# Transformer block: two feed-forward layers around gated linear and top-k attention

A Trainium2 kernel in Tile, and a series of changes to it. Each change is traced through the code, then its result is given.

The kernel runs one block on 1024 tokens of width 1024: a feed-forward layer, a mixer that joins gated linear attention with top-k sparse attention, and a second feed-forward layer, with layer norms between them. Most large matmuls use pairs of float32r tiles, a rounded high part made by ScalarE and a remainder made by VectorE. The feed-forward layers replace eight quadrant products by seven, and `down` accumulates each of these over 11 index steps in PSUM while `pieces` loads the residual into the `acc` tiles. The four PSUM banks beside `ps_pj` and `ps_tp` pass from pool to pool as phases end. Data dependencies (except between two TensorE instructions, which get queue order only) and slot releases are tracked by Tile and become semaphore waits; `in_order` and `behind` add scheduling edges without semaphores.

## The inputs

The reference program's inputs, by name, type and shape:

~~~text
x: float32 [1, 1024, 1024]
w_in: float32 [1, 1024, 3672]
w_gla_a2: float32 [1, 16, 256]
b_gla_a: float32 [1, 256]
gla_norm_g: float32 [1, 128]
w_out: float32 [1, 1024, 1024]
ffn1_w_gu: float32 [1, 1024, 5632]
ffn1_w_down: float32 [1, 2816, 1024]
ffn2_w_gu: float32 [1, 1024, 5632]
ffn2_w_down: float32 [1, 2816, 1024]
ln1_g: float32 [1, 1024]
ln1_b: float32 [1, 1024]
ln2_g: float32 [1, 1024]
ln2_b: float32 [1, 1024]
ln3_g: float32 [1, 1024]
ln3_b: float32 [1, 1024]
~~~

## The kernel

This version passes the check below. Parts that the changes do not touch are left out, as marked.

~~~python
from contextlib import ExitStack, contextmanager
import concourse.bass as bass
import concourse.tile as tile
from concourse import mybir
from concourse.masks import make_identity
F32 = mybir.dt.float32
F32R = mybir.dt.float32r
BF16 = mybir.dt.bfloat16
F16 = mybir.dt.float16
I32 = mybir.dt.int32
U8 = mybir.dt.uint8
AF = mybir.ActivationFunctionType
ALU = mybir.AluOpType
PSUM = bass.MemoryType.PSUM
DRAM = bass.MemoryType.DRAM
P = 128
T = 1024
D = 1024
KD = D // P
FF = 2816
NF = FF // P
NB = T // P
HT = T // 2
HP = P // 2
TOPK = 256
ALPHA = 2.0**0.25
LN_EPS = 1e-5
RMS_EPS = 1e-6
NEG = -3.0e38
DROP = -(2.0**100)
RING = 6
C_GQ, C_GK, C_GV, C_GG, C_GA = 0, 256, 512, 1024, 1536
C_DQ, C_DK, C_DV, C_IQ, C_IK, C_END = 1552, 2064, 2576, 3088, 3600, 3672
R_IW, R_GA = 64, 96
PIECES = {0: (4, 5, 6, 7), 1: (1, 4, 7), 2: (1, 4, 7), 3: (1, 4, 7), 4: (1, 4, 7)}
class Weights:
    def __init__(self, tc, pool):
        self.nc = tc.nc
        self.pool = pool
        self.descs = []
        self.made = []
        self.spare = ()
        self.more = None
        self.turn = 0
    def add(self, view, loads, clear=False):
        self.descs.append((view, loads, clear))
        return len(self.descs) - 1
    def need(self, first, last, ring=RING):
        top = min(first + ring - 1, len(self.descs) - 1)
        assert last <= top
        while len(self.made) <= top:
            self._make(len(self.made))
    def _make(self, i):
# ... lines 54 to 67 left out
        self.made.append((view(hi), view(lo)))
    def get(self, i):
        return self.made[i]
    def raw(self, name):
        self.turn += 1
        pool = self.more if self.more and self.turn % 2 else self.pool
        return pool.tile([P, 1024], F32, tag="raw", name=name, bufs=2)
    def pair(self, name):
        return [
            self.pool.tile([P, 1024], F32R, tag=t, name=f"{t}{name}", bufs=RING) for t in ("whi", "wlo")
        ]
    def split(self, dst, src):
        hi, lo = dst
        self.nc.scalar.activation(hi, src, AF.Copy)
        self.nc.vector.tensor_sub(lo, src, hi)
def v_cols(t):
    return t.rearrange("p (k f) -> p k f", k=KD)
def v_rows(t):
    return t.rearrange("p (k f) -> p k f", k=2)
def v_flat(t):
    return t
def whole(v):
    return v
class Block:
    def __init__(self, ctx, tc, aps):
        self.ctx = ctx
        self.tc = tc
        self.nc = tc.nc
        self.a = aps
        nc = self.nc
        E = ctx.enter_context
        self.const = E(tc.tile_pool(name="const", bufs=1))
        self.small = E(tc.tile_pool(name="small", bufs=3))
        self.dram = E(tc.tile_pool(name="dram", bufs=1, space=DRAM))
        self.wpool = E(tc.tile_pool(name="wpool", bufs=1))
        edge = E(tc.tile_pool(name="edge", bufs=1, side="right"))
        edge.tile([P, 96], U8, name="edge")
        self.ps_pj = E(tc.tile_pool(name="ps_pj", bufs=2, space=PSUM))
        self.ps_tp = E(tc.tile_pool(name="ps_tp", bufs=2, space=PSUM))
        self.ident = self.const.tile([P, P], F32, name="ident")
        make_identity(nc, self.ident)
        self.neghalf = self.const.tile([P, 4], F32, name="neghalf")
        nc.gpsimd.memset(self.neghalf, -0.5)
        self.stats = self.const.tile([P, NB, 2, 6], F32, name="stats")
        self.const.tile([P, 96], U8, name="pad")
        self.w = Weights(tc, self.wpool)
        self._ntile = 0
        self.loose = set()
        self.fill = []
        self.begun = []
        self.turn = 0
        self.unit = (self.ps_pj, "pj", 2)
        self.q_tiles = {}
    @contextmanager
    def in_order(self, *engines):
        body = self.nc.cur_bb.bb.instructions
        last = body[-1]
        yield
        body = self.nc.cur_bb.bb.instructions
        start = next(k for k in reversed(range(len(body))) if body[k] is last) + 1
        prev = {}
        for i in body[start:]:
            if i.engine in (engines or (mybir.EngineType.PE,)) and i.name not in self.loose:
                if i.engine in prev:
                    self.tc.add_manual_dep(
                        i,
                        prev[i.engine].name,
                        mybir.DependencyInfo(mybir.DependencyClass.NoSync, mybir.DependencyReason.DATA),
                        reason="in_order",
                    )
                prev[i.engine] = i
    @contextmanager
    def any_order(self):
        last = self.nc.cur_bb.bb.instructions[-1]
        yield
        body = self.nc.cur_bb.bb.instructions
        start = next(k for k in reversed(range(len(body))) if body[k] is last) + 1
        self.loose.update(i.name for i in body[start:])
    @contextmanager
    def behind(self, first, engine):
        last = self.nc.cur_bb.bb.instructions[-1]
        yield
        body = self.nc.cur_bb.bb.instructions
        start = next(k for k in reversed(range(len(body))) if body[k] is last) + 1
        i = next(i for i in body[start:] if i.engine == engine)
        assert first.engine == engine
        self.tc.add_manual_dep(
            i,
            first.name,
            mybir.DependencyInfo(mybir.DependencyClass.NoSync, mybir.DependencyReason.DATA),
            reason="behind",
        )
    def uid(self, s):
        self._ntile += 1
        return f"{s}_{self._ntile}"
    def new_half(self, slot, names=("xh", "xl"), shape=(P, KD, HT), dt=F32R):
        return [
            self.xpool.tile(list(shape), dt, tag=f"{s}{slot}", name=self.uid(s), bufs=1) for s in names
        ]
    def new_xT(self, slots=(0, 1)):
        halves = [self.new_half(i) for i in slots]
        return [[h[j] for h in halves] for j in range(2)]
    def split_T(self, src, b, xT, k0=0, k1=KD, bank=None):
# ... lines 171 to 173 left out
        for g in range(k0, k1, 4):
            pool, tag, n = bank or (self.ps_tp, "tp", 2)
            pt = pool.tile([P, 4, P], F32, tag=tag, name=self.uid("tp"), bufs=n)
# ... lines 177 to 180 left out
    def split_cat(self, c, b, xT):
        self.split_T(c, b, xT, k1=4)
        self.split_dsa(c, b, xT)
    def split_dsa(self, c, b, xT):
        xh, xl = [x[b // 4][:, 4:8, (b % 4) * P : (b % 4) * P + P] for x in xT]
        dsa = c[:, 512:].rearrange("p (k t) -> p k t", k=4)
        self.nc.scalar.activation(xh, dsa, AF.Copy)
        self.nc.vector.tensor_sub(xl, dsa, xh)
    def rsqrt(self, dst, src, n):
        self.nc.gpsimd.tensor_tensor(dst, src, self.neghalf[:, :n], ALU.pow)
    def bcast_row(self, pool, src, name):
        t = pool.tile([P, D], F32, tag=name, name=self.uid(name), bufs=1)
        self.tc.keep_in_program_order(self.nc.sync.dma_start(t, src.to_broadcast([P, D])))
        return t
    def normalize(self, t, st):
        nc = self.nc
        mv = self.small.tile([P, 2], F32, tag="mv", name=self.uid("mv"))
        nc.vector.bn_aggr(mv, st)
        ve = self.small.tile([P, 1], F32, tag="ve", name=self.uid("ve"))
        nc.vector.tensor_scalar(ve, mv[:, 1:2], LN_EPS, None, ALU.add)
        rs = self.small.tile([P, 1], F32, tag="rs", name=self.uid("rs"))
        self.rsqrt(rs, ve, 1)
        nc.vector.tensor_scalar(t, t, mv[:, 0:1], rs, ALU.subtract, ALU.mult)
    def layer_norm(self, t, g_bc, b_bc, st, scale=1.0):
        nc = self.nc
        mv = self.small.tile([P, 2], F32, tag="mv", name=self.uid("mv"))
        nc.vector.bn_aggr(mv, st)
        ve = self.small.tile([P, 1], F32, tag="ve", name=self.uid("ve"))
        nc.vector.tensor_scalar(ve, mv[:, 1:2], LN_EPS / scale**2, None, ALU.add)
        rs = self.small.tile([P, 1], F32, tag="rs", name=self.uid("rs"))
# ... lines 211 to 215 left out
    DOWN = (("A11", "11"), ("A12", "21"), ("S2", "T2"), ("S4", "22"), ("S1", "T1"), ("S3", "T3"), ("A22", "T4"))
    def two_sums(self, hl, first, second):
        for i, name in enumerate((first, second)):
            self.sums[name] = [t[:, 4 * i : 4 * i + 4, :] for t in hl]
    def turn_in(self, src, j, name):
        pt = self.ps_tp.tile([P, 4, P], F32, tag="tp", name=self.uid("tp"))
# ... lines 222 to 229 left out
        self.split_turned(src, j, name)
    def split_turned(self, src, j, name):
        dst = [t[:, :, j * P : (j + 1) * P] for t in self.sums[name]]
        self.w.split(dst, src.rearrange("p (k t) -> p k t", k=4))
    def split_in(self, src, j, name):
        self.w.split([t[:, j, :] for t in self.sums[name]], src)
    def feed(self, b, t):
        names = ("12", "22") if b >= NB // 2 else ("11", "21")
        for i, name in enumerate(names):
            self.turn_in(t[:, i * 512 : i * 512 + 512], b % 4, name)
# ... lines 240 to 265 left out
    def quad_weights(self, r, out):
        G = self.nc.gpsimd
# ... lines 268 to 283 left out
    def product(self, bank, left, right, start=True, stop=True):
        for k in range(4):
            self.step_of(bank, left, right, k, start and k == 0, stop and k == 3)
# ... lines 287 to 296 left out
    def bank(self, ps):
        pool, tag, n = ((ps, "y", 2), (ps, "z", 2), (self.ps_pj, "pj", 2))[self.turn % 3]
        self.turn += 1
        return pool.tile([P, HT], F32, tag=tag, name=self.uid("pq"), bufs=n)
    def c_tile(self, cp, name):
        i = self.made_c % sum(n for _, n in cp)
        self.made_c += 1
        pool, n = cp[0] if i < cp[0][1] else cp[1]
        return pool.tile([P, HT], F32, tag="c", name=self.uid(name), bufs=n)
    def quad(self, a, weights, ps, cp):
        nc = self.nc
        V = nc.vector
        def product(left, right):
            bank = self.bank(ps)
            self.product(bank, a[left], right)
            return bank
        def tile(name):
            return self.c_tile(cp, name)
# ... lines 315 to 333 left out
    def gate_up(self, w_gu, first, fills, ps, cp, h_dram, w_down, t_dram):
        nc = self.nc
        V = nc.vector
        def fill(items):
            assert not self.fill
            self.step = 0
            self.fill = list(items)
        def quad(g, i):
            a = {}
            w = self.quad_weights(self.quad_raw(w_gu, i * FF + 2 * g * P), a)
            next(w)
            return self.quad(a, w, ps, cp)
# ... lines 346 to 392 left out
    def down_sums(self, w_down, t_dram, i):
        nc = self.nc
        G = nc.gpsimd
# ... lines 396 to 408 left out
    def down(self, w_down, h_dram, t_dram, ps, load, after_block, after_all=None, ordered=None, room=None):
        nc = self.nc
        V = nc.vector
# ... lines 412 to 414 left out
        late, split = {}, []
        more = ng - 3 if room else 0
        def prepare(m, i, pool=None):
            name = self.DOWN[m][1]
            if name[0] == "T":
                j, c = {"T1": (0, 0), "T3": (0, 1), "T4": (1, 0), "T2": (1, 1)}[name]
                right = t_dram[i][j]
            else:
                j, c = [int(k) - 1 for k in name]
                f = 2 * i + j
                right = w_down[f * P : (f + 1) * P, :]
            if pool:
                hl = [pool.tile([P, 1024], F32R, tag=k, name=self.uid(k), bufs=more) for k in ("dhi", "dlo")]
                t = hl[1].bitcast(F32)
            else:
                t = self.w.raw(self.uid("rd"))
            nc.sync.dma_start(t[:, :HT], h_dram[i][m])
            nc.sync.dma_start(t[:, HT:], right[:, c * 512 : (c + 1) * 512])
            if not pool:
                hl = self.w.pair(self.uid("d"))
            self.w.split(hl, t)
            split[:] = nc.cur_bb.bb.instructions[-2:]
            return hl
        def upto(n):
            while len(made) < min(n, len(self.DOWN) * ng - more):
                made.append(prepare(*divmod(len(made), ng)))
        def ahead():
            i = ng - more + len(late)
            if i < ng:
                sp, act, dve = mybir.EngineType.SP, mybir.EngineType.Activation, mybir.EngineType.DVE
                first = next(k for k in reversed(nc.cur_bb.bb.instructions) if k.engine == sp)
                with self.in_order(sp), self.behind(first, sp), self.behind(split[0], act), self.behind(split[1], dve):
                    late[i] = prepare(last, i, room)
        def add(bank, r, m, i, cols=slice(0, HT)):
            hl = late[i] if m == last and i in late else made[m * ng + i]
            lh, ll = [x[:, r * P : (r + 1) * P] for x in hl]
            wh, wl = [x[:, HT:][:, cols] for x in hl]
            bank = bank[:, cols]
            for n, (left, right) in enumerate(((lh, wh), (lh, wl), (ll, wh))):
                nc.tensor.matmul(bank, left, right, start=(i == 0 and n == 0), stop=(i == ng - 1 and n == 2))
        def res(c, y):
            V.scalar_tensor_tensor(c, c, 2.0 * ALPHA, y, ALU.mult, ALU.add)
        def inc(c, y):
            V.tensor_add(c, c, y)
        def stat(b, c):
            V.bn_stats(stats[b][:, c, :], acc[b][:, c * 512 : (c + 1) * 512])
        def finish(name, r, p):
# ... lines 462 to 477 left out
            elif name == "A22":
                if room and r == 3:
                    for h, c in enumerate(halves):
                        if h:
                            p = self.ps_pj.tile([P, 512], F32, tag="pj", name=self.uid("pd"), bufs=2)
# ... lines 483 to 512 left out
        quarters = self.small.tile([P, 4, 6], F32, tag="st4", name=self.uid("st4"), bufs=1) if room else None
# ... lines 514 to 517 left out
        for m, (name, _) in enumerate(self.DOWN):
            pools = ((self.ps_tp, "tp"), (self.ps_pj, "pj")) if m % 2 else ((ps, "z"), (ps, "y"))
            out = [pool.tile([P, 512], F32, tag=t, name=self.uid("pd"), bufs=2) for pool, t in pools for _ in range(2)]
# ... lines 521 to 525 left out
            def add_all(bank, cols):
                for i in range(ng):
                    add(bank, 3, last, i, cols)
            if m == last and room:
                pinned.enter_context(self.in_order())
            for turn, grp in enumerate((range(0, 2), *([i] for i in range(2, ends[0])), ends)):
# ... lines 532 to 539 left out
                for r in range(4):
                    for i in grp:
                        if not (room and m == last and r == 3):
                            add(out[r], r, m, i)
                    if grp is ends:
                        finish(name, r, out[r])
                if m == last and turns:
                    after_all(*turns.pop(0), acc)
                if acc is None:
                    acc, u, pieces = load()
                elif grp is not ends and (m < 4 and (turn % 2 if m else turn > 3) if not room else turn in PIECES.get(m, ())):
                    next(pieces)
            pinned.close()
            for r in range(4):
# ... lines 554 to 557 left out
        def cols(c0):
            return w_in[:, c0 : c0 + P].rearrange("(k p) f -> p k f", p=P)
# ... lines 560 to 615 left out
    def proj_feat(self, u, i, xT, m=P):
        return list(self.proj_steps(u, i, xT, m))[-1]
    def proj_steps(self, u, i, xT, m=P):
        nc = self.nc
        xh, xl = xT[0][i], xT[1][i]
        wh, wl = self.w.get(u)
        pt = self.unit_bank("pf")
        for k in range(KD):
# ... lines 624 to 627 left out
    def unit_bank(self, name):
        pool, tag, n = self.unit
        return pool.tile([P, 512], F32, tag=tag, name=self.uid(name), bufs=n)
    def proj_tok(self, u, b, xT):
        return list(self.tok_steps(u, b, xT))[-1]
# ... lines 633 to 643 left out
    def index_parts(self, u, xT, ip, mT, between, later):
        nc = self.nc
        ik_hi = ip[0].tile([P, T], F32R, name="ik_hi")
        ik_lo = ip[0].tile([P, T], F32R, name="ik_lo")
        iq = []
        self.w.need(u["m"], u["iq"][3])
        for i in range(2):
            ts = slice(i * HT, (i + 1) * HT)
            iq.append([ip[i].tile([P, HT], F32R, name=f"iq{i}{h}") for h in range(8)])
# ... lines 653 to 676 left out
    def index_weights(self, mT, wI, half):
        nc = self.nc
        pw = self.ps_tp.tile([P, 4, 32], F32, tag="tp", name=self.uid("pw"))
# ... lines 680 to 685 left out
    def index_scores(self, b, parts, wI, ip, sp, ps, scores):
# ... lines 687 to 689 left out
        sc = scores[b] = sp.tile([P, n], F32, name=f"score{b}")
        w = n if n <= 512 else n // 2
        for c0 in range(0, n, w):
            for h in range(8):
                pt = ps[h % 2].tile([P, 512], F32, tag="ps", name=self.uid("ps"))
# ... lines 695 to 697 left out
                r = ip.tile([P, 512], F32, tag="relu", name=self.uid("relu"), bufs=2)
# ... lines 699 to 709 left out
    def search_keys(self, scores, keep, sp, tp):
        nc = self.nc
        V = nc.vector
        turn = sp.tile([P, 32], I32, name="turn")
# ... lines 714 to 718 left out
        for gi, grp in enumerate(((2, 3, 4, 5), (6,), (7,))):
            s = {"blocks": grp, "act": gi >= 1, "id": gi, "n": (grp[-1] + 1) * P}
            t = keep.tile([P, 3, len(grp)], I32, name=f"search{gi}")
            s.update((k, t[:, j, :]) for j, k in enumerate(("ge", "thr", "cnt")))
            state.append(s)
        def count(s, value):
            count = s["cnt"].bitcast(F32)
            for j, b in enumerate(s["blocks"]):
# ... lines 727 to 729 left out
                if s["act"]:
                    junk = tp.tile([P, 2 * T], BF16, tag="work", name=self.uid("junk"), bufs=1)
                    nc.scalar.activation(junk[:, :n], scores[b], AF.Sign, bias=thr, scale=-1.0, accum_out=cnt)
                else:
                    junk = sp.tile([P, s["n"]], U8, tag=f"junk{s['id']}", name=self.uid("junk"), bufs=1)
# ... lines 735 to 757 left out
    def keep_keys(self, b, score, found, one, big):
        V = self.nc.vector
# ... lines 760 to 765 left out
        upto = self.small.tile([P, 1], F32, tag="mx", name=self.uid("upto"))
        V.tensor_scalar(rest, score, tau, None, ALU.is_le, ALU.add, accum_out=upto)
        V.tensor_scalar(eq, score, tau, -DROP, ALU.is_equal, ALU.mult)
        left = self.small.tile([P, 1], F32, tag="nm", name=self.uid("left"))
# ... lines 770 to 775 left out
    def next_above(self, tau, score, n, big):
        V = self.nc.vector
        drop = big()
        cnt = self.small.tile([P, 1], F32, tag="mx", name=self.uid("na_cnt"))
        V.tensor_scalar(drop[:, :n], score, tau, None, ALU.is_gt, ALU.add, accum_out=cnt)
        V.tensor_scalar(drop[:, :n], score, tau, -NEG, ALU.is_le, ALU.mult)
        low = self.small.tile([P, 1], F32, tag="nm", name=self.uid("na_low"))
# ... lines 783 to 792 left out
        more = self.small.tile([P, 1], I32, tag="more", name=self.uid("na_more"), bufs=1)
        V.tensor_scalar(more, cnt, TOPK - 0.5, None, ALU.is_ge)
        V.copy_predicated(tau, more, low)
    def gla_masks(self, pool):
        nc = self.nc
        V = nc.vector
        col = pool.tile([P, P], I32, name="mcol")
        row = pool.tile([P, P], I32, name="mrow")
# ... lines 801 to 804 left out
        for s in range(6):
            L = 1 << s
            a = pool.tile([P, HP // L, L], I32, tag=f"ma{s % 2}", name=self.uid("ma"), bufs=1)
# ... lines 808 to 810 left out
            masks[L] = self.const.tile([P, HP // L, L], U8, name=f"mask{L}")
            V.tensor_scalar(masks[L], a, 1, None, ALU.is_equal)
        return masks
    def gla_pair(self, p, g, gp, go, sgp, ps, masks, consts, o_dram):
        nc = self.nc
        V = nc.vector
        mT, wa2, ba, ones, heads, kz, qz, qe = consts
        bT = gp.tile([P, T], F32, tag="bT", name=self.uid("bT"), bufs=1)
        az = [gp.tile([P, HT], F32, tag="ee", name=self.uid("az"), bufs=2) for _ in range(2)]
        mz = kz
        for i in range(2):
            pz = ps[0].tile([P, 512], F32, tag="ps", name=self.uid("pz"))
            nc.tensor.matmul(
                pz,
                wa2[R_GA : R_GA + 16, p * P : (p + 1) * P],
                mT[R_GA : R_GA + 16, i * HT : (i + 1) * HT],
# ... lines 827 to 829 left out
            )
            nc.scalar.activation(az[i], pz, AF.Abs, bias=ba[:, p : p + 1], scale=1.0)
            V.tensor_scalar(mz[i], pz, ba[:, p : p + 1], 0.0, ALU.add, ALU.min)
        for i in range(2):
# ... lines 834 to 849 left out
        ebl = gp.tile([P, 16], F32, tag="ebl", name=self.uid("ebl"), bufs=2)[:, :NB]
        nc.scalar.activation(ebl, bT.rearrange("p (b t) -> p b t", t=P)[:, :, P - 1], AF.Exp, scale=1.0 / 16)
        def turned_keys(i):
# ... lines 853 to 856 left out
            else:
                el = gp.tile([P, HT], F32, tag="ee", name=self.uid("el"), bufs=2)
# ... lines 859 to 862 left out
            pk = self.ps_tp.tile([P, 4, P], F32, tag="tp", name=self.uid("pk"))
            for j in range(4):
                nc.tensor.transpose(pk[:, j, :], ke[:, j * P : (j + 1) * P], self.ident)
            if not p:
                kt = gp.tile([P, 4, P], F32, tag="ee", name=self.uid("kt"), bufs=2)
            nc.scalar.activation(kt, pk, AF.Copy)
            return kt
        def states_of(i, kt):
            last = NB - 1 - 4 * i
            pkv = self.ps_tp.tile([P, 4, P], F32, tag="tp", name=self.uid("pkv"))
            for j in range(min(4, last)):
                for h in range(2):
                    rows = slice(h * 64, h * 64 + 64)
                    nc.tensor.matmul(
                        pkv[rows, j, :], kt[:, j, rows], gv[:, 4 * i + j, h * P : (h + 1) * P], start=True, stop=True
                    )
            del states[:-1]
            for j in range(min(4, last)):
                b = 4 * i + j
                new = gp.tile([P, P], F32, tag="state", name=self.uid("state"), bufs=5)
                if b == 0:
                    V.tensor_copy(new, pkv[:, j, :])
                else:
                    V.scalar_tensor_tensor(new, states[-1], ebl[:, b : b + 1], pkv[:, j, :], ALU.mult, ALU.add)
                states.append(new)
        for i in range(2):
# ... lines 889 to 894 left out
            at = go.tile([P, 4, 2, P], F32, tag="at", name=self.uid("at"), bufs=1)
            for step, L in enumerate((0, 64, 32, 16, 8, 4, 2, 1)):
                if p and L == 4:
                    kt = turned_keys(i)
                if L == 8:
                    eb = gp.tile([P, HT], F32, tag="ee", name=self.uid("eb"), bufs=2)
# ... lines 901 to 903 left out
                if L == 0:
                    qk = kz[1]
                    nc.gpsimd.tensor_mul(qk, gk[:, ts], gq[:, ts])
                    pd = self.ps_tp.tile([P, 8], F32, tag="tp", name=self.uid("pd"))
# ... lines 908 to 920 left out
                ee = gp.tile([P, HT], F32, tag="ee", name=self.uid("ee"), bufs=2)
# ... lines 922 to 932 left out
                pa = [t.tile([P, 4, HP], F32, tag="ps", name=self.uid("pa")) for t in ps]
                m = HP if L == HP else P
                for j in range(4):
                    for h in range(2):
                        rows = slice(h * 64, h * 64 + 64)
                        nc.tensor.matmul(
                            pa[h][:m, j, :],
                            kk[rows, j * P : j * P + m],
                            qq[rows, j * HP : (j + 1) * HP],
                            start=True,
                            stop=True,
                        )
                for h in range(2):
                    if L == HP:
                        nc.scalar.activation(at[:HP, :, h, HP:], pa[h][:HP], AF.Copy)
                    else:
                        V.copy_predicated(
                            at[:, :, h, :].rearrange("p a (n s l) -> p a n s l", s=2, l=L)[:, :, :, 1, :],
                            masks[L].unsqueeze(1).to_broadcast([P, 4, HP // L, L]),
                            pa[h].rearrange("p a (n l) -> p a n l", l=L),
                        )
                if p and L == 2:
                    states_of(i, kt)
                yield
            po = [t.tile([P, 4, P], F32, tag="ps", name=self.uid("po")) for t in ps]
            for j in range(4):
                b = 4 * i + j
                tk = slice(j * P, (j + 1) * P)
                for h in range(2):
                    vcols = slice(h * P, (h + 1) * P)
                    nc.tensor.matmul(po[h][:, j, :], at[:, j, h, :], gv[:, b, vcols], start=True, stop=(b == 0))
                if b > 0:
                    for h in range(2):
# ... lines 966 to 968 left out
            for h in range(2):
                ss = go.tile([P, 4], F32, tag="ss", name=self.uid("ss"), bufs=2)
                og = sgp.tile([P, 4, P], F32, tag=f"og{h}", name=self.uid("og"))
                sq = go.tile([P, P], BF16, tag="sq", name=self.uid("sq"), bufs=1)
# ... lines 973 to 975 left out
                rs = go.tile([P, 4], F32, tag="grs", name=self.uid("grs"), bufs=2)
                self.rsqrt(rs, ss, 4)
                for j in range(4):
                    V.scalar_tensor_tensor(
                        og[:, j, :],
                        po[h][:, j, :],
                        rs[:, j : j + 1],
                        gg[:, 4 * i + j, h * P : (h + 1) * P],
# ... lines 984 to 986 left out
                c0 = p * 256 + h * P
# ... lines 988 to 1003 left out
    def attend(self, kst, vt, bias, q_dram, qp, ep, tp, rp, steps, begin, turn, end):
        nc = self.nc
        V = nc.vector
        sums, es, ets, out = {}, {}, {}, {}
        STEPS = {0: 2, 1: 2, 2: 1, 3: 1, 4: 1, 5: 2, 6: 3, 7: 2, 8: 1, 9: 2, 10: 3, 11: 2, 12: 4, 13: 4, 16: 2, 17: 3, 18: 3}
        TURNS = {4: 0, 6: 1, 10: 2, 13: 3}
        FIRST = 4 * (NB // 2)
        def logits(x):
# ... lines 1012 to 1017 left out
            if h == 0:
                sums[b] = tp.tile([P, 16], F32, tag="sm", name=self.uid("sm"), bufs=2)[:, :8]
# ... lines 1020 to 1022 left out
            pl = ps.tile([P, nch, 512], F32, tag="lg", name=self.uid("lg"), bufs=2)
# ... lines 1024 to 1028 left out
            e = ep[x % 3].tile([P, T], F32, tag="e", name=self.uid("e"), bufs=1)
            mx = self.small.tile([P, 1], F32, tag="mx", name=self.uid("mx"))
# ... lines 1031 to 1040 left out
            nm = self.small.tile([P, 1], F32, tag="nm", name=self.uid("nm"))
# ... lines 1042 to 1044 left out
        def turned(x):
# ... lines 1046 to 1048 left out
            for g in range(0, b + 1, 4):
                m = min(4, b + 1 - g)
                pt = self.ps_tp.tile([P, 4, P], F32, tag="tp", name=self.uid("tpe"))
                for i in range(m):
                    nc.tensor.transpose(pt[:, i, :], e[:, (g + i) * P : (g + i + 1) * P], self.ident)
                et = tp.tile([P, 4, P], F32, tag="et", name=self.uid("et"), bufs=4)
# ... lines 1055 to 1058 left out
                ets[x].append(et)
        def values(p):
            b, q = divmod(p, 4)
            if q == 0:
                out[b] = self.ps_pj.tile([P, 4, P], F32, tag="pj", name=self.uid("pv"))
            et = [ets.pop(2 * p + j) for j in range(2)]
            for kb in range(b + 1):
                for j in range(2):
                    h = 2 * q + j
                    nc.tensor.matmul(
                        out[b][j * 64 : j * 64 + 64, q, :],
                        vt[kb // 4][:, kb % 4, h * 64 : (h + 1) * 64],
                        et[j][kb // 4][:, kb % 4, :],
                        start=(kb == 0),
                        stop=(kb == b),
                    )
        def spread(b, dsa):
            rc = rp.tile([P, 16], F32, tag="rc", name=self.uid("rc"), bufs=2)[:, :8]
            V.reciprocal(rc, sums.pop(b))
            self.settled = nc.cur_bb.bb.instructions[-1]
            pool, tag, n = (ps, "sp", 1) if b < 3 else (self.ps_tp, "tp", 2)
            rb = pool.tile([P, 4, P], F32, tag=tag, name=self.uid("rb"), bufs=n)
            for h in range(8):
                rows = slice(h % 2 * 64, h % 2 * 64 + 64)
                nc.tensor.matmul(
                    rb[rows, h // 2, :], rc[:, h : h + 1].to_broadcast([P, 64]), self.ident, start=True, stop=True
                )
            nc.scalar.activation(dsa, rb, AF.Copy)
# ... lines 1087 to 1097 left out
        ps = pools.enter_context(self.tc.tile_pool(name="ps_att0", bufs=1, space=PSUM, reuse_waits="tile"))
        unit = ps, "pf", 1
        ps.tile([P, 512], F32, tag="pf", name="pf_first", bufs=1)
        with self.in_order():
# ... lines 1102 to 1108 left out
            for p in range(4 * NB):
# ... lines 1110 to 1117 left out
                for j in range(2):
# ... lines 1119 to 1121 left out
                    if 2 * p + 3 + j == 2 * FIRST:
                        pools.close()
                        ps = pools.enter_context(self.tc.tile_pool(name="ps_att1", bufs=1, space=PSUM, reuse_waits="tile"))
# ... lines 1125 to 1130 left out
    def run(self):
# ... lines 1132 to 1136 left out
        x1_dram = self.dram.tile([T, D], F32, name="x1_dram")
        og_dram = self.dram.tile([T, 512], F32, name="og_dram")
        q_dram, k_dram = [
            [[self.dram.tile([512, HT], F32, name=f"{t}_{s}{i}") for s in ("hi", "lo")] for i in range(2)]
            for t in ("q", "k")
        ]
        dv_dram = [self.dram.tile([HT, 512], F32, name=f"dv_dram{i}") for i in range(2)]
        with tc.tile_pool(name="masks", bufs=1, reuse_waits="tile") as mkp:
            masks = self.gla_masks(mkp)
        h_dram = [
            [self.dram.tile([7, P, HT], F32, name=f"h{n}_dram{g}") for g in range(NF // 2)] for n in range(2)
        ]
        t_dram = [
            [self.dram.tile([2, P, D], F32, name=f"t{n}_dram{g}") for g in range(NF // 2)] for n in range(2)
        ]
        x2_dram = self.dram.tile([T, D], F32, name="x2_dram")
        firsts, seconds = range(NB // 2), range(NB // 2, NB)
        def front(n, first, t, held, left, ps, early, fed):
            V, G = nc.vector, nc.gpsimd
            def turned(j, name):
                src = {"T1": (j, 0), "T3": (j + 4, 0), "T2": (j + 4, 1), "T4": (j, 1)}
                src.update({"21": (j, 1), "12": (j + 4, 0), "22": (j + 4, 1)})
                def item():
# ... lines 1160 to 1164 left out
                    if (j, name) == (0, "T1"):
                        held.pop().close()
                        pool = left.enter_context(tc.tile_pool(name=f"t1_{n}", bufs=1, reuse_waits="tile"))
                        self.sums["T1"] = [pool.tile([P, 4, HT], F32R, name=f"t1{p}_{n}") for p in ("h", "l")]
# ... lines 1169 to 1174 left out
                    if (j, name) == (3, "T4"):
                        held.pop().close()
                        cp.append((left.enter_context(tc.tile_pool(name=f"prod{n}", bufs=1, reuse_waits="tile")), 8))
                return item
            def spread(at, gap, items):
                return [(at + int(gap * i), turned(*item)) for i, item in enumerate(items)]
            cp = [(left.enter_context(tc.tile_pool(name=f"early{n}", bufs=1, reuse_waits="tile")), 6)]
# ... lines 1182 to 1197 left out
        def back(n, ps, src, norm, after_block, *more):
            kept, st = ExitStack(), ExitStack()
            pools = {
                t: x.enter_context(tc.tile_pool(name=f"{t}{n}", bufs=1, side="right", reuse_waits="tile"))
# ... lines 1202 to 1204 left out
            def load():
                acc = [pools["acc_a" if b < 4 else "acc_b"].tile([P, D], F32, name=f"acc{n}_{b}") for b in range(NB)]
                if n == 2:
                    rows = [self.bcast_row(pools["u"], a[f"ln2_{t}"], f"x2_{t}") for t in ("g", "b")]
                def pieces():
                    sp = mybir.EngineType.SP
                    for b0, c in ((0, 0), (0, 1), (4, 1), (4, 0)):
                        cs = slice(c * 512, (c + 1) * 512)
                        for b in range(b0, b0 + 4):
                            first = next(k for k in reversed(nc.cur_bb.bb.instructions) if k.engine == sp)
                            with self.behind(first, sp) if n == 2 and (b0 or c) else ExitStack():
                                nc.sync.dma_start(acc[b][:, cs], src[b * P : (b + 1) * P, cs])
                            if n == 2:
                                nc.gpsimd.tensor_mul(acc[b][:, cs], acc[b][:, cs], rows[0][:, cs])
                                nc.gpsimd.tensor_add(acc[b][:, cs], acc[b][:, cs], rows[1][:, cs])
                            yield
                        if not ln:
                            ln.extend(self.bcast_row(pools["ln"], a[f"{norm}_{t}"], f"{t}_bc") for t in ("g", "b"))
                return acc, [pools["u"].tile([P, HT], F32, name=f"u{n}_{r}") for r in range(4)], pieces()
            room = st.enter_context(tc.tile_pool(name="late_pairs", bufs=1, reuse_waits="tile")) if n == 2 else None
# ... lines 1225 to 1229 left out
        def two_pools(name):
            held, tiles = [], {}
            for which, bs in (("first", firsts), ("second", seconds)):
                held.append(ExitStack())
                pool = held[-1].enter_context(tc.tile_pool(name=f"{name}_{which}", bufs=1, side="right", reuse_waits="tile"))
                tiles.update((b, pool.tile([P, D], F32, name=f"{name}{b}")) for b in bs)
            return held, tiles
        def half_pair(pool, name):
            return [pool.tile([P, KD, HT], F32R, name=f"{name}{p}") for p in ("h", "l")]
        def more_raw(n):
            st = ExitStack()
            st.callback(lambda: setattr(self.w, "more", None))
            self.w.more = st.enter_context(tc.tile_pool(name=f"raw{n}", bufs=1, side="right", reuse_waits="tile"))
            return st
# ... lines 1244 to 1246 left out
        ps_ff = ff_stack.enter_context(tc.tile_pool(name="ps_ff1", bufs=1, space=PSUM, reuse_waits="tile"))
        with ExitStack() as st:
            xp = st.enter_context(tc.tile_pool(name="sums1", bufs=1, reuse_waits="tile"))
# ... lines 1250 to 1253 left out
            def t(b, half):
                return xin[b][:, half * 512 : half * 512 + 512]
            def load(c, j, half):
                k = 4 * half + j
                nc.sync.dma_start(t(4 * c + j, half), a["xT"][k * P : (k + 1) * P, c * 512 : (c + 1) * 512])
# ... lines 1259 to 1262 left out
            with self.in_order():
                warm = self.ps_tp.tile([P, P], F32, tag="tp", name="warm")
# ... lines 1265 to 1273 left out
        self.xpool = xp_stack.enter_context(tc.tile_pool(name="xpool", bufs=1, reuse_waits="tile"))
        x1T = self.new_xT()
        def norm1(b, acc, ln, st):
            self.layer_norm(acc[b], *ln, st, scale=0.5)
            nc.sync.dma_start(x1_dram[b * P : (b + 1) * P, :], acc[b])
# ... lines 1279 to 1282 left out
        with ExitStack() as s2:
            bp = s2.enter_context(tc.tile_pool(name="bias", bufs=1, reuse_waits="tile"))
            sp = bp
            bias = {b: bp.tile([P, (b + 1) * P], BF16, name=f"bias{b}") for b in range(TOPK // P)}
            one = bp.tile([P, 64], F16, name="one")[:, :1]
# ... lines 1288 to 1291 left out
            with ExitStack() as s3:
                mp = s3.enter_context(tc.tile_pool(name="mix", bufs=1, reuse_waits="tile"))
                ps = [
                    s3.enter_context(tc.tile_pool(name=f"ps_mix{i}", bufs=2, space=PSUM, reuse_waits="tile"))
                    for i in range(2)
                ]
                mT = mp.tile([P, T], F32, name="mT")
                wa2 = mp.tile([P, 256], F32, name="wa2")
                nc.sync.dma_start(wa2[R_GA : R_GA + 16, :], a["w_gla_a2"][0])
                gn = mp.tile([P, P], F32, name="gn")
                ba = mp.tile([P, 16], F32, name="ba")[:, :2]
                nc.sync.dma_start(ba, a["b_gla_a"][0].rearrange("(t p) -> p t", p=P))
                nc.sync.dma_start(gn, a["gla_norm_g"].to_broadcast([P, P]))
                ones = mp.tile([P, 16], F32, name="onesf")[:, :1]
                nc.gpsimd.memset(ones, 1.0)
                s4 = ExitStack()
                ip = [s4.enter_context(tc.tile_pool(name="idx0", bufs=1, reuse_waits="tile"))]
# ... lines 1309 to 1321 left out
                ip += [s4.enter_context(tc.tile_pool(name=f"idx{i}", bufs=1, reuse_waits="tile")) for i in (1, 2)]
                wI = ip[2].tile([P, NB, 8], F32, name="wI")
                def early(parts):
                    self.index_weights(mT, wI, 0)
                    for b in range(TOPK // P, 4):
                        yield from self.index_scores(b, parts, wI, ip[2], sp, ps, scores)
# ... lines 1328 to 1330 left out
                gqk = s3.enter_context(tc.tile_pool(name="gqk", bufs=1, side="right", reuse_waits="tile"))
                sgp = s3.enter_context(tc.tile_pool(name="stage", bufs=2, side="right", reuse_waits="tile"))
                def stage_split(pt, dst, t, i, queue=nc.sync, part=None):
                    part = part or [sgp.tile([P, 512], F32R, tag=f"og{j}", name=self.uid("part")) for j in range(2)]
                    nc.scalar.activation(part[0], pt, AF.Copy)
                    nc.vector.tensor_sub(part[1], pt, part[0])
                    for j in range(2):
                        queue.dma_start(dst[i][j][t * P : (t + 1) * P, :], part[j].bitcast(F32))
                def dk_items():
                    for t, u in enumerate(um["dk"]):
                        self.w.need(u, u)
                        for i in range(2):
                            stage_split(self.proj_feat(u, i, x1T), k_dram, t, i)
                            yield
                tkp = s3.enter_context(tc.tile_pool(name="search", bufs=1, side="right", reuse_waits="tile"))
# ... lines 1346 to 1353 left out
                tp = s3.enter_context(tc.tile_pool(name="topk", bufs=1, reuse_waits="tile"))
                gp = s3.enter_context(tc.tile_pool(name="gla", bufs=1, reuse_waits="tile"))
                go = s3.enter_context(tc.tile_pool(name="gla_out", bufs=1, reuse_waits="tile"))
                qz = [gp.tile([P, HT // 2], F32, name=f"qz{j}") for j in range(2)]
                kz = [gp.tile([P, HT], F32, name=f"kz{j}") for j in range(2)]
                heads = gp.tile([P, 32], F32, name="heads")[:, :2]
# ... lines 1360 to 1362 left out
                qe = [go.tile([P, HT], F32, name=f"qe{h}") for h in range(2)]
# ... lines 1364 to 1367 left out
                def gla_items(p):
                    gq = gqk.tile([P, T], F32, tag="gq", name=f"gq{p}", bufs=1)
                    gk = gqk.tile([P, T], F32, tag="gk", name=f"gk{p}", bufs=1)
                    gv = go.tile([P, NB, 256], F32, tag="gv", name=f"gv{p}", bufs=1)
                    gg = go.tile([P, NB, 256], F32, tag="gg", name=f"gg{p}", bufs=1)
# ... lines 1373 to 1396 left out
                def dv_items():
                    u = um["dv"]
                    self.w.need(u, u + 3)
                    for b in range(NB):
                        st = sgp.tile([P, 512], F32, tag="og0", name=self.uid("stage"))
# ... lines 1402 to 1418 left out
                def gla(p):
                    return self.gla_pair(p, g_in, gp, go, sgp, ps, masks, consts, og_dram)
# ... lines 1421 to 1428 left out
                def fill():
                    yield from items
                    yield from dq_steps(DQ[:6], lambda i, t: (nc.scalar if i else nc.sync,))
                DQ = [(i, t) for i in range(2) for t in range(4)]
# ... lines 1433 to 1443 left out
                for b in scores:
                    big = lambda: tp.tile([P, T], F32, tag="work", name=self.uid("keep"), bufs=1)
                    with self.behind(self.begun[b - 7], mybir.EngineType.DVE) if b in (5, 6) else ExitStack():
                        bias[b] = self.keep_keys(b, scores[b], found[b], one, big)
            vp0 = cat_stack.enter_context(tc.tile_pool(name="att_v0", bufs=1, side="right", reuse_waits="tile"))
            catp = cat_stack.enter_context(tc.tile_pool(name="cat", bufs=4, side="right", reuse_waits="tile"))
            q0, vp, e0, e1, tp, e2, q1, rp = [
                s2.enter_context(tc.tile_pool(name=n, bufs=1, reuse_waits="tile"))
# ... lines 1452 to 1456 left out
            for i, pool in enumerate((q0, q1)):
                qq = pool.tile([P, 8, P], F32R, name=f"qq{i}")
                ql = pool.tile([P, 2, 4, P], F32R, name=f"ql{i}")
# ... lines 1460 to 1462 left out
            vt = [p.tile([P, 4, 512], F32, name=f"vt{i}") for i, p in enumerate((vp0, vp))]
            def load_keys(b0, b1):
                i, c0, c1 = b0 // 4, b0 % 4 * P, (b1 - 1) % 4 * P + P
                for e in range(2):
                    for j in range(2):
                        r0 = 64 * (e ^ j)
                        src = k_dram[i][j][:, c0:c1].rearrange("(q e d) t -> e d q t", e=2, d=64)
                        nc.sync.dma_start(kst[e][r0 : r0 + 64, :, b0 * P : b1 * P].bitcast(F32), src[e])
            def load_values(b0, b1):
                i = b0 // 4
                rows = dv_dram[i][b0 % 4 * P : (b1 - 1) % 4 * P + P, :]
                nc.sync.dma_start(vt[i][:, b0 % 4 : (b1 - 1) % 4 + 1, :], rows.rearrange("(b t) f -> t b f", t=P))
# ... lines 1475 to 1481 left out
            def begin(b):
                c = catp.tile([P, D], F32, tag="cat", name=self.uid("cat"))
# ... lines 1484 to 1490 left out
                return c
            def turn(b, c, bank):
                if b == 0:
                    c0.extend([t] for t in self.new_half(1))
                self.split_T(c, b, c0, k1=4, bank=bank)
                if b == 0:
                    self.split_dsa(c, b, c0)
            def end(b, c):
                if b in (2, 3):
                    e = (mybir.EngineType.SP, mybir.EngineType.Activation)[b - 2]
                    late.append(next(i for i in reversed(nc.cur_bb.bb.instructions) if i.engine == e))
                if 0 < b < 4:
                    self.split_dsa(c, b, c0)
# ... lines 1504 to 1518 left out
        with ExitStack() as st, ExitStack() as ff_stack:
            xp = st.enter_context(tc.tile_pool(name="sums2", bufs=1, reuse_waits="tile"))
            ln_stack = ExitStack()
            lp = ln_stack.enter_context(tc.tile_pool(name="ln2", bufs=1, reuse_waits="tile"))
            gb = xp.tile([P, P], F32, name="ln2_gb")[:, : 2 * KD].rearrange("p (i k) -> p i k", i=2)
# ... lines 1524 to 1532 left out
            for b in range(4, NB):
# ... lines 1534 to 1537 left out
                xh = lp.tile([P, 512], F32, tag="xh", name=self.uid("x1h"), bufs=2)
# ... lines 1539 to 1554 left out
            ps_ff = ff_stack.enter_context(tc.tile_pool(name="ps_ff2", bufs=1, space=PSUM, reuse_waits="tile"))
# ... lines 1556 to 1576 left out
            def norm2(b, acc, ln, st):
                self.layer_norm(acc[b], *ln, st, scale=0.5)
                for c in range(2):
                    cs = slice(c * 512, (c + 1) * 512)
                    nc.sync.dma_start(out[0, b * P : (b + 1) * P, cs], acc[b][:, cs])
            back(2, ps_ff, x2_dram, "ln3", norm2)[1].close()
            raw_stack.close()
    def interleave(self, main, side, n, rest=True):
        for _ in main:
            for _ in range(n):
                next(side, None)
        if rest:
            for _ in side:
                pass
INS = [
# ... lines 1592 to 1608 left out
def emit(tc, aps):
    with ExitStack() as ctx:
        Block(ctx, tc, aps).run()
def kernel(**inputs):
# ... lines 1613 to 1617 left out
    for name in INS:
        arr = np.ascontiguousarray(inputs[name])
        arrays[f"in_{name}_dram"] = arr
        aps[name] = nc.dram_tensor(
# ... lines 1622 to 1624 left out
    aps["xT"] = nc.dram_tensor("in_xT_dram", (D, T), F32, kind="ExternalInput").ap()
    aps["out"] = nc.dram_tensor("out_0_dram", (1, T, D), F32, kind="ExternalOutput").ap()
# ... lines 1627 to 1631 left out
~~~

## The check

Each version is built for the chip and then run in the instruction-level simulator with its race detector on. The run must end, and the outputs must be finite and agree with the reference within bounds. A version can fail by a data race (a PSUM bank conflict among them), a semaphore race, a deadlock, NaN or inf, wrong values, a read of memory that it has not written, or a refusal by the build. The simulator fills memory that was never written with NaN and refuses most reads of bytes that still belong to an earlier tile. Tile gives a tile its slot at its first write; tiles of one tag take their slots in the order in which the code first writes them, while other ready work may be reordered; a deadlock over slots is found when the kernel is built.

## Change 1, to the kernel above

~~~diff
--- before.py
+++ after.py
@@ -1207,13 +1207,10 @@
                 if n == 2:
                     rows = [self.bcast_row(pools["u"], a[f"ln2_{t}"], f"x2_{t}") for t in ("g", "b")]
                 def pieces():
-                    sp = mybir.EngineType.SP
                     for b0, c in ((0, 0), (0, 1), (4, 1), (4, 0)):
                         cs = slice(c * 512, (c + 1) * 512)
                         for b in range(b0, b0 + 4):
-                            first = next(k for k in reversed(nc.cur_bb.bb.instructions) if k.engine == sp)
-                            with self.behind(first, sp) if n == 2 and (b0 or c) else ExitStack():
-                                nc.sync.dma_start(acc[b][:, cs], src[b * P : (b + 1) * P, cs])
+                            nc.sync.dma_start(acc[b][:, cs], src[b * P : (b + 1) * P, cs])
                             if n == 2:
                                 nc.gpsimd.tensor_mul(acc[b][:, cs], acc[b][:, cs], rows[0][:, cs])
                                 nc.gpsimd.tensor_add(acc[b][:, cs], acc[b][:, cs], rows[1][:, cs])
~~~

The change drops the `behind` ties that held most of the second `back`'s loads into `acc` behind an earlier SP instruction, leaving each `dma_start` in `pieces` free of that ordering. Two things are to be checked: whether no `acc` load issued early on SP waits for space whose release needs a later SP load, and whether every load from `x2_dram` still follows the write of those rows.

Each `acc` tile has its own name, and so its own tag, and takes its slot at its first write. The removed tie covered twelve of the sixteen loads; group (0, 0) was free already. `load()` draws the tiles from pools that are open by then, so tiles that held this space earlier belong to closed pools, and all their readers stand earlier in the code. The space comes free only when those readers are placed, and the SP loads that feed them are placed before them. An `acc` load therefore cannot sit on SP in front of a load that its own space needs. `ahead` still ties its loads to an earlier SP instruction, and those fill `late_pairs`, whose pairs no product but the last one uses.

`x2_dram` comes from `self.dram.tile([T, D], F32, name="x2_dram")`, so a load carries a tracked dependency on the stores of its rows. The tie was `NoSync`, an issue order only. The Trainium skill's page "DMA: Bandwidth & Descriptors" says that queue order does not order completion; the semaphore does, and it stays.

Verdict: it passes the check.

Result: the version passed the check.

## Change 2, to the kernel above

~~~diff
--- before.py
+++ after.py
@@ -547,7 +547,7 @@
                     after_all(*turns.pop(0), acc)
                 if acc is None:
                     acc, u, pieces = load()
-                elif grp is not ends and (m < 4 and (turn % 2 if m else turn > 3) if not room else turn in PIECES.get(m, ())):
+                elif m < 4 and grp is not ends and (turn % 2 if m else turn > 3):
                     next(pieces)
             pinned.close()
             for r in range(4):
~~~

The change makes `down` advance `pieces` by one rule for both calls, so the second call no longer uses the turns in `PIECES`. Two things are to be checked: whether the new rule advances `pieces` exactly as often as it yields when `room` is set, and whether the `acc` loads in their new places can get their space without holding up SP loads that the release needs.

`pieces` yields 4 · 4 = 16 times. Turn 0 takes `range(0, 2)`, and each later turn takes one index until `ends`. `PIECES` reached 4 + 4 · 3 = 16 advances, which needs turn 7 before `ends`. The call without `room` runs this loop by the new rule and needs the same 16, which fits only with `ends` at turn 8. With the same `ends` in the second call, product 0 advances at turns 4 to 7 and products 1 to 3 at turns 1, 3, 5 and 7: 4 + 3 · 4 = 16.

Compared one by one, load 6 moves from turn 4 to turn 3 of product 1, load 9 from turn 4 to turn 1 of product 2, and load 16 from product 4 to product 3. No load moves later, so `finish` meets every half loaded. `load()` makes all eight tiles before the first `next(pieces)`, from pools already open. The earlier holders of that space have all their accesses before any of these turns. Each `behind(first, sp)` points to an instruction earlier in the code, so no SP load needed for the release of that space waits on an `acc` load.

Verdict: it passes the check.

Result: the version passed the check.

## Change 3, to the kernel above

~~~diff
--- before.py
+++ after.py
@@ -32,7 +32,7 @@
 C_GQ, C_GK, C_GV, C_GG, C_GA = 0, 256, 512, 1024, 1536
 C_DQ, C_DK, C_DV, C_IQ, C_IK, C_END = 1552, 2064, 2576, 3088, 3600, 3672
 R_IW, R_GA = 64, 96
-PIECES = {0: (4, 5, 6, 7), 1: (1, 4, 7), 2: (1, 4, 7), 3: (1, 4, 7), 4: (1, 4, 7)}
+PIECES = {0: (4, 5, 6, 7), 1: (1, 5, 9), 2: (1, 5, 9), 3: (1, 5, 9), 4: (1, 5, 9)}
 class Weights:
     def __init__(self, tc, pool):
         self.nc = tc.nc
~~~

The change moves the turns at which the second `down` call advances `pieces`, for products 1 to 4, from 1, 4, 7 to 1, 5, 9. Two things are to be checked: whether every half of `acc` is loaded before `finish` first uses it, and whether turn 9 exists and is not the `ends` turn, so that `pieces` is still advanced through all its loads.

`pieces` makes sixteen loads in the order `((0, 0), (0, 1), (4, 1), (4, 0))`, four blocks each. Columns 0 to 511 of `acc[4]` are the thirteenth load. Both halves are read: `res` and `inc` take `c` as an input, `stat` reads `acc[b][:, c * 512 : (c + 1) * 512]`, and `norm2` stores both. That left half needs thirteen advances first.

`ng` is 22 // 2 = 11. Turn 0 takes `range(0, 2)`, and each later single-index turn t takes index t + 1. Turn 9 would take index 10, and `ends[0]` would then be at least 11, past the product's last index. So turn 9 is `ends` itself or does not exist, and `grp is not ends` shuts it out. Product 0 advances four times and products 1 to 4 twice each: 4 + 4 · 2 = 12. The advances stop after group (4, 1).

That group gave `acc[4]` its slot by writing columns 512 to 1023. Columns 0 to 511 were not written, so the first read of them meets bytes that still belong to an earlier tile.

Verdict: it reads memory that it has not written, or goes out of bounds.

Result: the version read memory that it had not written, or went out of bounds.

~~~text
RuntimeError: Attempt to read data for sbuf tensor acc2_4_15302 (id: 1931) accessed memory that's potentially conflicting with
  - t1l_2_12227 (line 1168, 
~~~
